# A change to a kernel

A Trainium2 kernel in raw Bass. Each change is traced through the code before it is run; then its result is given, and at the end why.

## The inputs

From the reference program:

~~~python
D_MODEL = 2048
BATCH = 1
SEQ = 256
DEPTH = 2
N_MIXERS = 2
HEAD_DIM = 64
N_HEADS = D_MODEL // HEAD_DIM
SWA_KV_HEADS = 8
SWA_GROUP = N_HEADS // SWA_KV_HEADS
WINDOW = 128
BLOCK = 128
ROPE_THETA = 500000.0
ROT_DIM = HEAD_DIM // 4
D_FF = int(math.ceil((8 * D_MODEL / 3) / 256) * 256)
N_SWA = (DEPTH + 1) // 2
N_FOX = DEPTH // 2
RMS_EPS = 1e-6
kernel_name = "hybrid_swa_sink_fox_swiglu_sandwich"
_drawn_inputs = setup_inputs
def setup_inputs(seed: int = 0) -> dict:
    key = jax.random.key(seed)
    ks = jax.random.split(key, 10)
    f32 = jnp.float32
    x = jax.random.normal(ks[0], (BATCH, SEQ, D_MODEL), f32)
    positions = jnp.broadcast_to(jnp.arange(SEQ, dtype=jnp.int32), (BATCH, SEQ)).astype(jnp.int32)
    norm_gains = 1.0 + 0.05 * jax.random.normal(ks[1], (DEPTH, 4, D_MODEL), f32)
    swa_in_dim = (N_HEADS + 2 * SWA_KV_HEADS) * HEAD_DIM
    swa_w_in = jax.random.normal(ks[2], (N_SWA, D_MODEL, swa_in_dim), f32) * D_MODEL ** -0.5
    swa_sinks = 0.5 * jax.random.normal(ks[3], (N_SWA, N_HEADS), f32)
    swa_w_out = jax.random.normal(ks[4], (N_SWA, N_HEADS * HEAD_DIM, D_MODEL), f32) * (N_HEADS * HEAD_DIM) ** -0.5
    fox_in_dim = 3 * N_HEADS * HEAD_DIM + N_HEADS
    fox_w_in = jax.random.normal(ks[5], (N_FOX, D_MODEL, fox_in_dim), f32) * D_MODEL ** -0.5
    fox_b_f = 2.0 + 0.5 * jax.random.normal(ks[6], (N_FOX, N_HEADS), f32)
    fox_w_out = jax.random.normal(ks[7], (N_FOX, N_HEADS * HEAD_DIM, D_MODEL), f32) * (N_HEADS * HEAD_DIM) ** -0.5
    ffn_w_gate_up = jax.random.normal(ks[8], (DEPTH, D_MODEL, 2 * D_FF), f32) * D_MODEL ** -0.5
    ffn_w_down = jax.random.normal(ks[9], (DEPTH, D_FF, D_MODEL), f32) * D_FF ** -0.5
    return {"x": x, "positions": positions, "norm_gains": norm_gains,
            "swa_w_in": swa_w_in, "swa_sinks": swa_sinks, "swa_w_out": swa_w_out,
            "fox_w_in": fox_w_in, "fox_b_f": fox_b_f, "fox_w_out": fox_w_out,
            "ffn_w_gate_up": ffn_w_gate_up, "ffn_w_down": ffn_w_down}
def setup_inputs(seed=0):
    import zlib
    import numpy as np
    out = dict(_drawn_inputs(seed))
    spreads = {}
    factors = {}
    for name, (base, spread) in spreads.items():
        noise = np.random.default_rng([zlib.crc32(name.encode()), seed]).standard_normal(out[name].shape)
        drawn = base * np.exp(spread * noise) if base else spread * noise
        out[name] = __import__('jax').numpy.asarray(drawn.astype(out[name].dtype))
    for name, factor in factors.items():
        out[name] = (out[name] * factor).astype(out[name].dtype)
    return out
~~~

## The kernel

This version passes the check below. Parts that the changes do not touch are left out, as marked.

~~~python
from contextlib import ExitStack
import concourse.bass as bass
import numpy as np
from concourse import mybir
from concourse.alu_op_type import AluOpType as ALU
F32 = mybir.dt.float32
F32R = mybir.dt.float32r
I32 = mybir.dt.int32
ACT = mybir.ActivationFunctionType
AX = mybir.AxisListType
P = 128
D = 2048
SEQ = 256
NT = SEQ // P
KT = D // P
CH = 512
NC_D = D // CH
DH = 64
NH = D // DH
GH = CH // DH
NG = NH // GH
# ... lines 22 to 31 left out
UT = 16
STEPS = NT * UT
RING = 24
STAGE = 8
PAIR = 2
NSTAGE = STAGE // PAIR
LOOP_UNITS = 3
LT = LOOP_UNITS * UT
SWA_UNITS = 2 + NG
FOX_UNITS = 3 * NG
U_SWA = 0
U_SWA_OUT = U_SWA + SWA_UNITS
U_FFN = [U_SWA_OUT + NC_D, 0]
U_FOX = U_FFN[0] + 3 * FG
U_FOX_OUT = U_FOX + FOX_UNITS
U_FFN[1] = U_FOX_OUT + NC_D
U_END = U_FFN[1] + 3 * FG
STD = dict(tr=4, first=6, every=4, o0=18, qk0=21, o1=26)
LAST = dict(tr=2, first=3, every=3, o0=12, o1=18)
HP = GH // 2
X0_STEPS = (22, 24, 26, 28)
X0_REST_STEPS = (24, 26, 28, 30)
# ... lines 54 to 62 stand in the diff
    if not last:
        return s // UT, s % UT
    if s < 24:
        return s // 12, s % 12
    return (s - 24) // 4, 12 + s % 4
def transposes_in_order():
    number = {}
    def use(*key):
        number[key] = len(number)
    for u in range(SWA_UNITS + 1):
        if u in (1, 3, 4, 5, 6):
            use("qk", {1: 0}.get(u, u - 1), 1)
        if u >= 3:
            use("o", u - 3, 0)
        if u in (0, 2, 3, 4, 5):
# ... lines 78 to 98 stand in the diff
        def sb(name, shape, dt=F32):
            return ctx.enter_context(nc.sbuf_tensor(name, shape, dt))
        def sem(name):
            return ctx.enter_context(nc.semaphore(name))
        ring_hi = sb("ring_hi", [P, RING, CH], F32R)
        ring_lo = sb("ring_lo", [P, RING, CH], F32R)
        stage = sb("stage", [P, STAGE, CH])
        x_sb = sb("x_sb", [P, NT, D])
        a_hi = sb("a_hi", [P, KT, SEQ], F32R)
        a_lo = sb("a_lo", [P, KT, SEQ], F32R)
        ident = sb("ident", [P, P])
# ... lines 110 to 126 left out
        pre_r = sb("pre_r", [P, NT])
# ... lines 128 to 134 left out
        KB = 1024
# ... lines 136 to 138 left out
        def at(name, offset, shape, dt=F32):
            return nc.alloc_sbuf_tensor_at(name, shape, dt, offset=base + offset)
# ... lines 141 to 143 left out
        k_t = at("k_t", 24 * KB, [P, GH // 2, SEQ])
        q_t = at("q_t", 28 * KB, [P, GH // 2, SEQ])
# ... lines 146 to 151 left out
        h_hi = at("h_hi", 0, [P, 4, SEQ], F32R)
        h_lo = at("h_lo", 4 * KB, [P, 4, SEQ], F32R)
        h_sb = at("h_sb", 8 * KB, [P, NT, CH])
        fg_raw = at("fg_raw", 0, [P, KT, NH])
        fg_hi = at("fg_hi", 2 * KB, [P, KT, NH], F32R)
        fg_lo = at("fg_lo", 4 * KB, [P, KT, NH], F32R)
# ... lines 158 to 163 stand in the diff
        bank = [ctx.enter_context(nc.psum_tensor(f"bank{b}", [P, CH], F32)) for b in range(8)]
        main = bank[0:4]
        o_ps, tr_ps = bank[2], bank[3]
        s_ps = bank[4:6]
        xt_ps = bank[6:8]
        x_ps = [bank[b] for b in (6, 7, 4, 5)]
        x_loaded = [sem(f"x_loaded{n}") for n in range(NT * NC_D)]
        gains_loaded, pos_loaded, sinks_loaded, bf_loaded, sinks_turned = (
            sem(n) for n in ("gains_loaded", "pos_loaded", "sinks_loaded", "bf_loaded", "sinks_turned"))
        consts_made, gains_tr, gains_made, trig_step, rope_made = (sem(n) for n in ("consts_made", "gains_tr", "gains_made", "trig_step", "rope_made"))
        ident_made, rope_part = sem("ident_made"), sem("rope_part")
        raw_loaded = [sem(f"raw_loaded{k}") for k in range(NSTAGE)]
        hi_ready, lo_ready, tile_used = sem("hi_ready"), sem("lo_ready"), sem("tile_used")
        proj_done, proj_read, roped = sem("proj_done"), sem("proj_read"), sem("roped")
        tr_done, tr_read = sem("tr_done"), sem("tr_read")
        scored, row_maxed, maxed, exped = sem("scored"), sem("row_maxed"), sem("maxed"), sem("exped")
        pt_done, pt_read, pv_done = sem("pt_done"), sem("pt_read"), sem("pv_done")
        sink_diff, sink_exp, den_added, den_inverted = (sem(n) for n in ("sink_diff", "sink_exp", "den_added", "den_inverted"))
        divided, den_wide = sem("divided"), sem("den_wide")
        ot_hi = [sem(f"ot_hi{t}") for t in range(NT)]
        ot_lo = [sem(f"ot_lo{t}") for t in range(NT)]
        gate_done, gate_read, up_done, hidden = sem("gate_done"), sem("gate_read"), sem("up_done"), sem("hidden")
        ht_done, ht_hi, ht_lo = sem("ht_done"), sem("ht_hi"), sem("ht_lo")
        down_done, y_added, y_squared = sem("down_done"), sem("y_added"), sem("y_squared")
# ... lines 188 to 193 stand in the diff
        zt_read, z_done = sem("zt_read"), sem("z_done")
        fz_dve, fz_act, tri_made, cum_done, cum_made, cum_stored = (sem(n) for n in ("fz_dve", "fz_act", "tri_made", "cum_done", "cum_made", "cum_stored"))
        cum_loaded = [sem(f"cum_loaded{k}") for k in range(4)]
        biased, stored = sem("biased"), sem("stored")
        cum_dram = nc.dram_tensor("cum_scratch", (NH, SEQ), F32, kind="Internal").ap()
        def weights(u, i, pr):
# ... lines 200 to 204 left out
            if u < U_FFN[0]:
                G, half = divmod(pr, 2)
# ... lines 207 to 209 left out
            if u < U_FOX or u >= U_FFN[1]:
                layer = 0 if u < U_FOX else 1
# ... lines 212 to 226 left out
        def gain_row(u):
            if u < U_SWA_OUT:
                return 0
            if U_FOX <= u < U_FOX_OUT:
                return 4
            for layer in range(2):
                if U_FFN[layer] <= u < U_FFN[layer] + 3 * FG and (u - U_FFN[layer]) % 3 < 2:
                    return 4 * layer + 2
# ... lines 235 to 244 stand in the diff
            return slice(n * CH, (n + 1) * CH)
        def whole_program(loop, unit):
# ... lines 247 to 260 left out
        def ffn_part(u):
            for layer in range(2):
                if U_FFN[layer] <= u < U_FFN[layer] + 3 * FG:
                    return (layer, *divmod(u - U_FFN[layer], 3))
            return None
        def attended(u):
            if 3 <= u <= 6:
                return u - 3
            if U_FOX + 3 <= u <= U_FOX_OUT and (u - U_FOX) % 3 == 0:
                return NG + (u - U_FOX) // 3 - 1
            return None
        def pair_step(when, s, k):
            m, rest = divmod(s - when["first"], when["every"])
            return m - k if rest == 0 and 0 <= m - k < HP else None
# ... lines 275 to 281 stand in the diff
            found = []
            if holds_qk(u) and s == (28 if u == U_FOX else 24 if attended(u) is None else STD["qk0"]):
                found.append((u, 0))
            if holds_qk(u - 1) and s == (LAST if u == U_SWA_OUT or u == U_FOX_OUT else STD)["tr"]:
# ... lines 286 to 295 left out
        def wait_swept(eng, u, i, t, n=0):
            ffn = ffn_part(u)
            if t == 1:
                eng.wait_ge(tile_used, UT * u + (4 * (n + 1) if ffn and ffn[2] == 2 else UT) + LT * i)
            elif ffn is None:
                eng.wait_ge(proj_done, mixer_unit(u) + 1 + LOOP_UNITS * i)
            elif ffn[2] < 2:
                eng.wait_ge((gate_done, up_done)[ffn[2]], ffn[0] * FG + ffn[1] + 1 + i)
            else:
                eng.wait_ge(down_done, NC_D * (ffn[0] * FG + ffn[1]) + n + 1 + NC_D * i)
# ... lines 306 to 314 left out
        def _(sp):
            def load_x(t, q):
                sp.dma_start(x_sb[:, t, col(q)], x[0, tok(t), col(q)]).then_inc(x_loaded[2 * q + t], 16)
            def unit(u, i):
                for pr in range(UT // PAIR):
# ... lines 320 to 322 left out
                    slot = pair % NSTAGE
# ... lines 324 to 327 left out
                    if U_SWA_OUT <= u < U_FFN[0]:
                        for a, rows in enumerate(weights(u, i, pr)):
                            sp.dma_start(to[DH * a:DH * (a + 1)], rows).then_inc(raw_loaded[slot], 16)
                    else:
                        sp.dma_start(to, weights(u, i, pr)).then_inc(raw_loaded[slot], 16)
            whole_program(lambda n: sp.Fori(0, n), unit)
            for t in range(NT):
                for q in range(NC_D):
                    sp.wait_ge(x_new, 8 * 3 + 4 * t + q + 1)
                    sp.dma_start(out[0, tok(t), col(q)], x_sb[:, t, col(q)]).then_inc(stored, 16)
            sp.wait_ge(stored, 16 * NT * NC_D)
        @block.scalar
        def _(act):
            act.dma_start(gains_in[:, :], norm_gains.rearrange("l g (k p) -> (l g k) p", p=P)).then_inc(gains_loaded, 16)
            def round_tile(u, i, j):
# ... lines 343 to 346 left out
                if n >= RING:
                    act.wait_ge(tile_used, n - RING + 1 + LT * i)
                row = gain_row(u)
                src = stage[:, n % STAGE, :]
                if row is None:
                    nc.scalar.activation(ring_hi[:, n % RING, :], src, ACT.Identity).then_inc(hi_ready, 1)
                else:
                    nc.scalar.activation(ring_hi[:, n % RING, :], src, ACT.Identity,
                                         scale=g_t[:, row * KT + j:row * KT + j + 1]).then_inc(hi_ready, 1)
            def x_heads(b, t, q):
                n, ps = x_part(b, t, q)
                act.wait_ge(xt_done, n + 1)
                nc.scalar.activation(a_hi[:, 4 * q:4 * q + 4, tok(t)],
                                     ps[:, :].rearrange("p (k m) -> p k m", k=4), ACT.Identity).then_inc(xt_hi, 1)
            def x_squares(b, t):
                act.wait_ge(xt_done, x_part(b, t, NC_D - 1)[0] + 1)
                nc.scalar.activation(y_sb[:, t, :], x_sb[:, t, :], ACT.Square, accum_out=xsq[:, t:t + 1]).then_inc(x_squared, 1)
            def chunk_squares(t, q):
# ... lines 365 to 370 stand in the diff
                    nc.scalar.activation(y_sb[:, t, col(n)], main[t][:, :], ACT.Identity)
                    nc.scalar.activation(main[t][:, :], main[t][:, :], ACT.Square,
                                         accum_out=ssq[:, t, n:n + 1]).then_inc(proj_read, 1)
                    return
                act.wait_ge(pre_rstd, (0 if u < U_FOX else 4) + t + 1)
                if is_v(u):
                    if u > U_FOX + 1:
                        act.wait_ge(pv_done, 2 * (NG + (u - U_FOX) // 3) + 2 * i)
                    dst = v_sb[:, t, :]
                else:
                    before = stg_before(u, t)
                    if before is not None:
                        act.wait_ge(tr_done, before + 1 + TR_LOOP * i)
                    dst = stg[:, t, :]
                src = main[t][:, :]
                if 0 < u < U_FOX and not is_v(u):
                    dst = dst.rearrange("p (h a d) -> p a h d", a=2, d=DH)
                    src = src.rearrange("p (a h d) -> p a h d", a=2, d=DH)
                nc.scalar.activation(dst, src, ACT.Identity, scale=pre_r[:, t:t + 1]).then_inc(proj_read, 1)
# ... lines 390 to 398 left out
            def sink_terms(G, g4):
                if G < NG:
                    act.wait_ge(sink_diff, 2 * G + g4 + 1)
                    nc.scalar.activation(sink_e[:, 4 * g4:4 * g4 + 4, :], sink_e[:, 4 * g4:4 * g4 + 4, :],
                                         ACT.Exp).then_inc(sink_exp, 1)
            def read_spread(G, i, g4):
                act.wait_ge(tr_done, TR[("o", G, g4)] + 1 + TR_LOOP * i)
                first = 4 * (G % NG) + 2 * g4 + 4 * i
                nc.scalar.activation(o_t[:, bass.ds(first, 2), :], tr_ps[:, :].rearrange("p (k m) -> p k m", k=2),
                                     ACT.Identity).then_inc(tr_read, 1)
# ... lines 409 to 415 stand in the diff
                if s == FG_STEPS["split"]:
                    act.wait_ge(fg_loaded, 16)
                    for k in range(KT):
                        nc.scalar.activation(fg_hi[:, k, :], fg_raw[:, k, :], ACT.Identity,
                                             scale=g_t[:, 4 * KT + k:4 * KT + k + 1]).then_inc(fg_hi_made, 1)
# ... lines 421 to 425 left out
            def unit(u, i):
                ffn = ffn_part(u)
                G = attended(u)
                when = LAST if u in (U_SWA_OUT, U_FOX_OUT) else STD
                first_of_ffn = ffn and ffn[1:] == (0, 0)
                for s in range(STEPS):
                    if s == 0 and u > 1 and ffn_part(u - 1) is None:
# ... lines 433 to 444 stand in the diff
                            read_projection(u, i, 0)
                        if U_FOX <= u <= U_FOX + 1:
                            forget_gate(s + STEPS * (u - U_FOX))
                    if G is not None:
# ... lines 449 to 458 left out
                    if ffn:
                        layer, g, part = ffn
                        f = layer * FG + g
                        if part == 1 and s in (0, 2):
                            t = s // 2
                            wait_swept(act, u - 1, i, t)
                            act.wait_ge(pre_rstd, 2 * (2 * layer + 1) + t + 1)
                            if g > 0:
                                act.wait_ge(ht_done, 2 * (f - 1) + t + 1 + 2 * i)
                            nc.scalar.activation(h_sb[:, t, :], main[t][:, :], ACT.Silu,
                                                 scale=pre_r[:, t:t + 1]).then_inc(gate_read, 1)
# ... lines 470 to 512 left out
        def _(dve):
            def rest_tile(u, i, j):
# ... lines 515 to 520 left out
                else:
                    nc.vector.scalar_tensor_tensor(out=lo, in0=src, scalar=g_t[:, row * KT + j:row * KT + j + 1], in1=hi,
                                                   op0=ALU.mult, op1=ALU.subtract).then_inc(lo_ready, 1)
# ... lines 524 to 529 left out
            def x_mean(b, t):
                if b == 0:
                    dve.wait_ge(x_squared, NT * NC_D)
                    nc.vector.tensor_reduce(xsq[:, t:t + 1], ssq[:, t, :], AX.X, ALU.add).then_inc(x_sum, 1)
                    dve.wait_ge(x_sum, t + 1)
                else:
                    dve.wait_ge(x_squared, NT * NC_D + NT * (b - 1) + t + 1)
# ... lines 537 to 543 stand in the diff
                dve.wait_ge(post_sum, 2 * (b - 1) + t + 1)
                nc.vector.tensor_scalar(post_ms[:, t:t + 1], post_ms[:, t:t + 1], 1.0 / D, EPS, ALU.mult, ALU.add).then_inc(post_mean, 1)
# ... lines 546 to 552 stand in the diff
            def residual_sum(b, t, q):
                if q == 0:
                    dve.wait_ge(post_rstd, 2 * (b - 1) + t + 1)
                dve.wait_ge(y_gained, y_gain_count(b, t, q))
                nc.vector.scalar_tensor_tensor(out=x_sb[:, t, col(q)], in0=y_sb[:, t, col(q)], scalar=post_r[:, t:t + 1],
                                               in1=x_sb[:, t, col(q)], op0=ALU.mult, op1=ALU.add).then_inc(x_new, 1)
# ... lines 559 to 567 stand in the diff
                first = 4 * (G % NG) + 2 * g4 + 4 * i
                o = o_t[:, bass.ds(first, 2), :]
                nc.vector.tensor_tensor(o, o_ps[:, :].rearrange("p (k m) -> p k m", k=2), o, ALU.mult).then_inc(divided, 1)
            def masked_max(G, i, m, a):
# ... lines 572 to 580 left out
                else:
                    dve.wait_ge(biased, n - GH * NG + 1 + GH * i)
# ... lines 583 to 591 left out
                nc.vector.tensor_scalar(neg_mx[:, j, :], row_mx[:, j, :], -1.0, None, ALU.mult).then_inc(maxed, 1)
            def read_probabilities(G, i, m, a):
                dve.wait_ge(pt_done, GH * G + 2 * m + a + 1 + GH * i)
                nc.vector.tensor_copy(prob_t[:, a, :], xt_ps[a][:, 0:3 * P]).then_inc(pt_read, 1)
            def sink_difference(G, g4):
                if G < NG:
                    h = GH * G + 4 * g4
                    dve.wait_ge(maxed, h + 4)
                    nc.vector.tensor_tensor(sink_e[:, 4 * g4:4 * g4 + 4, :], neg_mx[:, 4 * g4:4 * g4 + 4, :],
                                            sinks_p[:, h:h + 4].unsqueeze(2).to_broadcast([P, 4, NT]), ALU.add).then_inc(sink_diff, 1)
# ... lines 602 to 612 left out
            def o_rests(layer, kp, t):
                dve.wait_ge(ot_hi[t], 8 * layer + kp + 1)
                nc.vector.tensor_tensor(a_lo[:, 2 * kp:2 * kp + 2, tok(t)], o_t[:, 2 * kp:2 * kp + 2, tok(t)],
                                        a_hi[:, 2 * kp:2 * kp + 2, tok(t)].bitcast(F32), ALU.subtract).then_inc(ot_lo[t], 1)
# ... lines 617 to 641 left out
            def read_cumulated():
                dve.wait_ge(cum_done, 1)
                dve.wait_ge(z_done, 1)
                nc.vector.tensor_scalar(cum_t[:, :], s_ps[0][0:NH, 0:SEQ], -1.0 / SCALE, None, ALU.mult).then_inc(cum_made, 1)
            def unit(u, i):
# ... lines 647 to 649 left out
                for s in range(STEPS):
# ... lines 651 to 675 left out
                        if s in (18, 27):
                            x_mean(b, s // 27)
# ... lines 678 to 688 stand in the diff
                        if s + STEPS * (u - U_FOX) == FG_STEPS["read"]:
                            read_cumulated()
                    if G is not None:
                        m = pair_step(when, s, 0)
                        if m is not None:
# ... lines 694 to 707 left out
                    if ffn:
                        layer, g, part = ffn
                        f = layer * FG + g
                        if (part, s) in ((1, 17), (2, 1)):
# ... lines 712 to 714 left out
                            nc.vector.scalar_tensor_tensor(out=h_sb[:, t, :], in0=main[2 + t][:, :], scalar=pre_r[:, t:t + 1],
                                                           in1=h_sb[:, t, :], op0=ALU.mult, op1=ALU.mult).then_inc(hidden, 1)
                        if (part, s) in ((1, 22), (2, 6)):
                            t = 0 if part == 1 else 1
                            dve.wait_ge(ht_hi, 2 * f + t + 1 + 2 * i)
                            nc.vector.tensor_tensor(h_lo[:, :, tok(t)], xt_ps[t][:, :].rearrange("p (k m) -> p k m", k=4),
                                                    h_hi[:, :, tok(t)].bitcast(F32), ALU.subtract).then_inc(ht_lo, 1)
# ... lines 722 to 728 left out
            def add_y(u, f, i, g, k):
                t, n = divmod(k, NC_D)
                wait_swept(dve, u, i, t, n)
                dst = y_sb[:, t, col(n)]
# ... lines 733 to 795 left out
        def _(pool):
# ... lines 797 to 822 left out
            def rope(u, t):
# ... lines 824 to 833 left out
                nc.gpsimd.tensor_tensor(tmp[:, :, HALF:ROT], v[:, :, 0:HALF], s2, ALU.mult).then_inc(rope_part, 1)
                n = 2 * (2 * r + t)
                pool.wait_ge(rope_part, n + 1)
                nc.gpsimd.tensor_tensor(v[:, :, 0:ROT], v[:, :, 0:ROT], c, ALU.mult).then_inc(rope_part, 1)
                pool.wait_ge(rope_part, n + 2)
                nc.gpsimd.tensor_tensor(v[:, :, 0:ROT], v[:, :, 0:ROT], tmp[:, :, :], ALU.add).then_inc(roped, 1)
            def widen(G, i, g4):
                n = 2 * G + g4
                pool.wait_ge(den_inverted, n + 1 + 2 * i)
                if n > 0:
                    pool.wait_ge(tr_done, TR[("o", G, 0) if g4 else ("o", G - 1, 1)] + 1 + TR_LOOP * i)
                of_heads = rden[:, 4 * g4:4 * g4 + 4, :].rearrange("p j t -> p t j").unsqueeze(3).to_broadcast([P, NT, 4, DH])
                nc.gpsimd.tensor_tensor(rden_w[:, :, :].rearrange("p t (j d) -> p t j d", d=DH), of_heads,
                                        ones[:, 0:1].unsqueeze(2).unsqueeze(3).to_broadcast([P, NT, 4, DH]), ALU.mult).then_inc(den_wide, 1)
            def load_cum(c, i, j):
                pool.dma_start(cum_b[:, j % 4, :], cum_dram[bass.ds(GH * c + j + GH * i, 1), :].to_broadcast([P, SEQ])).then_inc(
                    cum_loaded[j % 4], 16)
            def bias(c, i, j):
                n = GH * c + j
                pool.wait_ge(cum_loaded[j % 4], 16 * (GH // 4 * c + j // 4 + 1) + 16 * (GH // 4) * i)
                pool.wait_ge(pt_done, GH * NG + (n - 3 if j >= 4 else GH * c) + GH * i)
# ... lines 855 to 858 left out
                nc.gpsimd.tensor_tensor(pb[:, 2 * P:3 * P], cb[:, P:SEQ], mask[:, 2, :], ALU.add).then_inc(biased, 1)
                if j + 4 < GH:
                    pool.wait_ge(biased, n + 1 + GH * i)
# ... lines 862 to 868 stand in the diff
            def load_gains(b):
                layer, which = divmod(b - 1, 2)
                pool.dma_start(g_b[:, :], norm_gains[layer, 2 * which + 1, :].partition_broadcast(P)).then_inc(gb_loaded, 16)
            for t in range(NT):
                rstd(pre_ms, pre_r, t, pre_mean, t + 1, pre_rstd)
# ... lines 874 to 883 left out
            for layer in range(2):
                pool.wait_ge(pv_done, 2 * NG * (layer + 1))
                load_gains(2 * layer + 1)
                for b in (2 * layer + 1, 2 * layer + 2):
                    post(b, 0)
                    if b == 2:
                        pool.wait_ge(tile_used, UT * U_FOX)
# ... lines 891 to 898 left out
                if layer == 0:
# ... lines 900 to 907 left out
                    with pool.Fori(0, NG) as c:
# ... lines 909 to 912 left out
                        for g4 in range(2):
                            widen_looped(c, g4)
                        pool.wait_ge(biased, GH * c + GH)
        @block.tensor
        def _(pe):
            def product(dst, hi_a, lo_a, hi_w, lo_w, start, stop):
# ... lines 919 to 924 stand in the diff
                    pe.wait_ge(x_loaded[n], 16)
                else:
# ... lines 927 to 932 left out
            def free_tr(n, i):
                if n >= 1:
                    pe.wait_ge(tr_read, n + TR_LOOP * i)
            def transpose_qk(u, i, t):
# ... lines 937 to 943 stand in the diff
                    last = nc.tensor.transpose(tr_ps[:, k * P:(k + 1) * P], src[:, k * P:(k + 1) * P], ident[:, :])
                last.then_inc(tr_done, 1)
            def spread_denominators(G, i, g4):
                pe.wait_ge(den_wide, 2 * G + g4 + 1 + 2 * i)
                free_tr(TR[("o", G, g4)], i)
                for k in range(2):
                    for t in range(NT):
                        last = nc.tensor.transpose(tr_ps[:, (2 * k + t) * P:(2 * k + t + 1) * P], rden_w[:, t, k * P:(k + 1) * P], ident[:, :])
# ... lines 952 to 959 stand in the diff
                for lo, hi, keys in ((0, P, P), (P, SEQ, SEQ)):
                    for a in range(2):
                        rows = slice(DH * a, DH * (a + 1))
                        last = nc.tensor.matmul(s_ps[a][:, lo:lo + keys], q_t[rows, m, lo:hi], k_t[rows, b, 0:keys], start=True, stop=True)
# ... lines 964 to 974 left out
            def times_v(G, i, m):
# ... lines 976 to 978 left out
                for part, (lo, hi) in enumerate(((0, 2 * P), (2 * P, 3 * P))):
                    for a in range(2):
                        if part == 0:
                            pe.wait_ge(pt_read, n + a + 1 + GH * i)
                        v0 = DH * (2 * G + a) if G < NG else DH * (2 * m + a)
                        dst = o_ps[DH * a:DH * (a + 1), SEQ * (m % 2) + P * part:SEQ * (m % 2 + 1)]
# ... lines 985 to 992 stand in the diff
                    last = nc.tensor.transpose(xt_ps[t][:, k * P:(k + 1) * P], h_sb[:, t, k * P:(k + 1) * P], ident[:, :])
                last.then_inc(ht_done, 1)
            def forget_gate():
                pe.wait_ge(fg_lo_made, KT)
                for k in range(KT):
# ... lines 998 to 1005 left out
            def cumulate():
                pe.wait_ge(fz_dve, 3)
                pe.wait_ge(tri_made, 2)
                dst = s_ps[0]
                nc.tensor.matmul(dst[0:NH, 0:P], fz[:, 4, 0, :], tri[:, :], start=True, stop=True)
                nc.tensor.matmul(dst[0:NH, P:SEQ], fz[:, 4, 0, :], ones[:, :].to_broadcast([P, P]), start=True, stop=False)
                nc.tensor.matmul(dst[0:NH, P:SEQ], fz[:, 4, 1, :], tri[:, :], start=False, stop=True).then_inc(cum_done, 1)
# ... lines 1013 to 1018 left out
            def accumulator(u, i, t, j):
                ffn = ffn_part(u)
                if ffn is None:
                    m = mixer_unit(u)
                    if j == 0:
# ... lines 1024 to 1031 stand in the diff
                if part < 2:
                    n = 2 * part + t
                    if j == 0:
# ... lines 1035 to 1041 stand in the diff
                    if t == 0:
                        pe.wait_ge(gate_read if n < 2 else hidden, 2 * f + n % 2 + 1 + 2 * i)
                    else:
# ... lines 1045 to 1048 left out
            def unit(u, i):
# ... lines 1050 to 1054 left out
                for s in range(STEPS):
# ... lines 1056 to 1059 left out
                    input_block(u, s, t, j, last_order)
                    if down and j == 0:
                        pe.wait_ge(ht_lo, 2 * (ffn[0] * FG + ffn[1]) + t + 1 + 2 * i)
# ... lines 1063 to 1070 stand in the diff
                        if ffn is None:
                            done = proj_done
                        else:
# ... lines 1074 to 1086 left out
                            spread_denominators(G, i, 0)
                        if s == when["o1"]:
                            spread_denominators(G, i, 1)
# ... lines 1090 to 1095 stand in the diff
                            transpose_gates()
                        if s + STEPS * (u - U_FOX) == FG_STEPS["cumulate"]:
                            cumulate()
# ... lines 1099 to 1112 left out
            nc.tensor.transpose(tr_ps[:, 0:P], gains_in[:, :], ident[:, :]).then_inc(gains_tr, 1)
# ... lines 1114 to 1127 left out
~~~

## The check

Each version is built for the chip and then run in the instruction-level simulator with its race detector on. The run must end, and the outputs must be finite and agree with the reference within bounds. A version can fail by a data race, a semaphore race, a deadlock, NaN or inf, wrong values, a read of memory that it has not written, or a refusal by the build. The simulator fills memory that was never written with NaN and refuses most reads of bytes that still belong to an earlier tile.

## Change 1, to the kernel above

~~~diff
--- before.py
+++ after.py
@@ -54,9 +54,11 @@
 X_STEPS = (8, 11, 14, 18)
 X_REST_STEPS = (10, 13, 16, 20)
 FG_STEPS = dict(split=34, gate=42, copy=44, turn=46, z=48, exp=50, log=52, cumulate=56, read=57)
-EARLY_O = {20 + 2 * kp: kp for kp in range(5)}
-LATE_O = {0: [(5, 0), (0, 1)], 2: [(1, 1)], 4: [(2, 1)], 6: [(3, 1)], 8: [(4, 1)], 10: [(5, 1)],
-          20: [(6, 0), (6, 1)], 24: [(7, 0), (7, 1)]}
+EARLY_O = [{20 + 2 * kp: [(kp, 0)] for kp in range(5)},
+           {20 + 2 * kp: [(kp, 0), (kp, 1)] for kp in range(6)}]
+LATE_O = [{0: [(5, 0), (0, 1)], 2: [(1, 1)], 4: [(2, 1)], 6: [(3, 1)], 8: [(4, 1)], 10: [(5, 1)],
+           20: [(6, 0), (6, 1)], 24: [(7, 0), (7, 1)]},
+          {20: [(6, 0), (6, 1)], 24: [(7, 0), (7, 1)]}]
 def step_order(s, first=False, last=False):
     if first:
         return s // 4 % 2, s // 8 * 4 + s % 4
@@ -78,21 +80,14 @@
             use("qk", u, 0)
         if u >= 3:
             use("o", u - 3, 1)
-    for c in range(NG + 1):
-        u = U_FOX + 3 * c
-        if c > 0:
-            use("qk", u - 1, 1)
-            use("o", NG + c - 1, 0)
-        if c < NG:
-            use("qk", u, 0)
-        if c > 0:
-            use("o", NG + c - 1, 1)
-        if c < NG:
-            use("qk", u, 1)
-            use("qk", u + 2, 0)
+    use("qk", U_FOX, 0)
+    use("qk", U_FOX, 1)
+    for c in range(NG):
+        use("o", NG + c, 0)
+        use("o", NG + c, 1)
     return number
 TR = transposes_in_order()
-TR_LOOP = TR[("qk", U_FOX + 6, 0)] - TR[("qk", U_FOX + 3, 0)]
+TR_LOOP = TR[("o", NG + 1, 0)] - TR[("o", NG, 0)]
 def build(nc, x, positions, norm_gains, swa_w_in, swa_sinks, swa_w_out,
           fox_w_in, fox_b_f, fox_w_out, ffn_w_gate_up, ffn_w_down, out):
     with ExitStack() as ctx:
@@ -158,6 +153,8 @@
         tri = at("tri", 6 * KB, [P, P])
         fz = at("fz", 7 * KB, [P, 6, NT, NH])
         cum_t = at("cum_t", 9 * KB, [NH, SEQ])
+        r_wide = at("r_wide", 12 * KB, [P, NT, P])
+        r_row = at("r_row", 47 * KB, [P, SEQ])
         rope_tmp = at("rope_tmp", 41 * KB, [P, GH, ROT])
         gains_in = at("gains_in", 0, [P, P])
         trig = at("trig", 1 * KB, [P, 8, NT, HALF])
@@ -188,6 +185,8 @@
         gb_loaded, post_sum, post_mean, post_rstd = sem("gb_loaded"), sem("post_sum"), sem("post_mean"), sem("post_rstd")
         y_gained, x_new = sem("y_gained"), sem("x_new")
         x_sum = sem("x_sum")
+        r_widened, r_turned, r_spread = sem("r_widened"), sem("r_turned"), sem("r_spread")
+        turned_read = sem("turned_read")
         x_squared, pre_mean, pre_rstd = sem("x_squared"), sem("pre_mean"), sem("pre_rstd")
         xt_done, xt_hi, xt_lo = sem("xt_done"), sem("xt_hi"), sem("xt_lo")
         fg_loaded, fg_hi_made, fg_lo_made, fg_done = sem("fg_loaded"), sem("fg_hi_made"), sem("fg_lo_made"), sem("fg_done")
@@ -235,10 +234,18 @@
             return None
         def mixer_unit(u):
             return u - U_SWA if u < U_FFN[0] else SWA_UNITS + NC_D + u - U_FOX
+        def is_turned(u):
+            return U_FOX < u < U_FOX_OUT and (u - U_FOX) % 3 != 1
+        def reads(u, t):
+            return 2 * sum(1 for v in range(u) if ffn_part(v) is None and not is_turned(v)) + t + 1
+        def reads_loop(u):
+            return 2 if U_FOX + 3 <= u <= U_FOX_OUT - 3 else 0
+        def turned_reads(u, h):
+            return 2 * sum(1 for v in range(u) if is_turned(v)) + h + 1
         def stg_before(u, t):
             if u < U_FOX:
                 return None if u == 0 else TR[("qk", 0 if u == 2 else u - 1, t)]
-            return TR[("qk", 5, t)] if u == U_FOX else TR[("qk", u - (1 if (u - U_FOX) % 3 == 0 else 2), t)]
+            return TR[("qk", 5, t)]
         def tok(t):
             return slice(t * P, (t + 1) * P)
         def col(n):
@@ -275,7 +282,7 @@
         def head_slot(G, m, a):
             return 2 * m + a
         def holds_qk(u):
-            return u in (0, 2, 3, 4, 5) or (U_FOX <= u < U_FOX_OUT and (u - U_FOX) % 3 != 1)
+            return u in (0, 2, 3, 4, 5) or u == U_FOX
         def qk_transposed(u, s):
             if u <= 1:
                 return [(0, t) for t in range(NT) if (u, s) == (1, 14 + 6 * t)]
@@ -365,6 +372,8 @@
                 nc.scalar.activation(y_sb[:, t, col(q)], x_sb[:, t, col(q)], ACT.Square,
                                      accum_out=ssq[:, t, q:q + 1]).then_inc(x_squared, 1)
             def read_projection(u, i, t):
+                if is_turned(u):
+                    return
                 wait_swept(act, u, i, t)
                 n = out_chunk(u)
                 if n is not None:
@@ -409,7 +418,10 @@
             def o_heads(layer, kp, t):
                 G, g4 = divmod(kp, 2)
                 act.wait_ge(divided, 2 * (NG * layer + G) + g4 + 1)
-                wait_swept(act, (U_SWA_OUT, U_FOX_OUT)[layer] - 1, 0, t)
+                if layer == 0:
+                    wait_swept(act, U_SWA_OUT - 1, 0, t)
+                else:
+                    act.wait_ge(tile_used, UT * (U_FOX_OUT - 1) + 2 * kp + 2)
                 nc.scalar.activation(a_hi[:, 2 * kp:2 * kp + 2, tok(t)], o_t[:, 2 * kp:2 * kp + 2, tok(t)],
                                      ACT.Identity).then_inc(ot_hi[t], 1)
             def forget_gate(s):
@@ -433,12 +445,15 @@
                         read_projection(u - 1, i, 1)
                     if u == 0 and s in (4, 10):
                         read_projection(0, i, s // 10)
-                    if u + 1 in (U_SWA_OUT, U_FOX_OUT) and s in EARLY_O:
-                        o_heads(0 if u < U_FOX else 1, EARLY_O[s], 0)
+                    if u + 1 in (U_SWA_OUT, U_FOX_OUT):
+                        layer = 0 if u < U_FOX else 1
+                        for kp, t in EARLY_O[layer].get(s, ()):
+                            o_heads(layer, kp, t)
                     if ffn is None:
                         if u in (U_SWA_OUT, U_FOX_OUT):
-                            for kp, t in LATE_O.get(s, ()):
-                                o_heads(0 if u < U_FOX else 1, kp, t)
+                            layer = 0 if u < U_FOX else 1
+                            for kp, t in LATE_O[layer].get(s, ()):
+                                o_heads(layer, kp, t)
                             if s == 28:
                                 read_projection(u, i, 0)
                         elif u > 0 and s == 16:
@@ -537,7 +552,7 @@
                 nc.vector.tensor_scalar(pre_ms[:, t:t + 1], xsq[:, t:t + 1], 1.0 / D, EPS, ALU.mult, ALU.add).then_inc(pre_mean, 1)
             def y_mean(b, t):
                 if b % 2:
-                    dve.wait_ge(proj_read, 2 * mixer_unit((U_FFN[0] if b == 1 else U_FFN[1]) - 1) + t + 1)
+                    dve.wait_ge(proj_read, reads((U_FFN[0] if b == 1 else U_FFN[1]) - 1, t))
                 else:
                     dve.wait_ge(y_squared, 8 * (b // 2 - 1) + 4 * t + 4)
                 nc.vector.tensor_reduce(post_ms[:, t:t + 1], ssq[:, t, :], AX.X, ALU.add).then_inc(post_sum, 1)
@@ -546,7 +561,7 @@
             def y_gain(b, t, q):
                 dve.wait_ge(gb_loaded, 16 * b)
                 if b % 2:
-                    dve.wait_ge(proj_read, 2 * mixer_unit((U_FFN[0] if b == 1 else U_FFN[1]) - NC_D + q) + t + 1)
+                    dve.wait_ge(proj_read, reads((U_FFN[0] if b == 1 else U_FFN[1]) - NC_D + q, t))
                 else:
                     dve.wait_ge(y_squared, 8 * (b // 2 - 1) + 4 * t + q + 1)
                 nc.vector.tensor_tensor(y_sb[:, t, col(q)], y_sb[:, t, col(q)], g_b[:, col(q)], ALU.mult).then_inc(y_gained, 1)
@@ -559,9 +574,22 @@
             def read_transposed(u, i, t):
                 n = TR[("qk", u, t)]
                 dve.wait_ge(tr_done, n + 1 + TR_LOOP * i)
-                is_k = u in (0, U_FOX) or (u > U_FOX and (u - U_FOX) % 3 == 0)
-                dst = k_t if is_k else q_t
+                dst = k_t if u in (0, U_FOX) else q_t
                 nc.vector.tensor_copy(dst[:, :, tok(t)], tr_ps[:, :].rearrange("p (k m) -> p k m", k=GH // 2)).then_inc(tr_read, 1)
+            def widen_rstd():
+                for t in range(NT):
+                    dve.wait_ge(pre_rstd, 4 + t + 1)
+                    last = nc.vector.tensor_copy(r_wide[:, t, :], pre_r[:, t:t + 1].to_broadcast([P, P]))
+                last.then_inc(r_widened, 1)
+            def read_rstd():
+                dve.wait_ge(r_turned, 1)
+                nc.vector.tensor_copy(r_row[:, :], xt_ps[0][:, 0:SEQ]).then_inc(r_spread, 1)
+            def read_turned(u, i, h):
+                wait_swept(dve, u, i, h)
+                dve.wait_ge(r_spread, 1)
+                dst = k_t if (u - U_FOX) % 3 == 0 else q_t
+                nc.vector.tensor_tensor(dst[:, 2 * h:2 * h + 2, :], main[h][:, :].rearrange("p (k m) -> p k m", k=2),
+                                        r_row[:, :].unsqueeze(1).to_broadcast([P, 2, SEQ]), ALU.mult).then_inc(turned_read, 1)
             def divide_output(G, i, g4):
                 dve.wait_ge(tr_read, TR[("o", G, g4)] + 1 + TR_LOOP * i)
                 dve.wait_ge(pv_done, 2 * G + g4 + 1 + 2 * i)
@@ -678,11 +706,21 @@
                     if ffn is None:
                         for v, t in qk_transposed(u, s):
                             read_transposed(v, i, t)
-                        if u + 1 in (U_SWA_OUT, U_FOX_OUT) and s in EARLY_O:
-                            o_rests(0 if u < U_FOX else 1, EARLY_O[s], 0)
+                        if u == U_FOX + 1 and s == 3:
+                            widen_rstd()
+                        if u == U_FOX + 1 and s == 9:
+                            read_rstd()
+                        if is_turned(u) and s == (20 if G is not None else 17):
+                            read_turned(u, i, 0)
+                        if is_turned(u - 1) and s == 1:
+                            read_turned(u - 1, i, 1)
+                        if u + 1 in (U_SWA_OUT, U_FOX_OUT):
+                            layer = 0 if u < U_FOX else 1
+                            for kp, t in EARLY_O[layer].get(s, ()):
+                                o_rests(layer, kp, t)
                         if u in (U_SWA_OUT, U_FOX_OUT):
                             layer = 0 if u < U_FOX else 1
-                            for kp, t in LATE_O.get(s, ()):
+                            for kp, t in LATE_O[layer].get(s, ()):
                                 o_rests(layer, kp, t)
                         if U_FOX <= u <= U_FOX + 1:
                             forget_gate(s + STEPS * (u - U_FOX))
@@ -862,7 +900,7 @@
                     load_cum(c, i, j + 4)
             def widen_looped(c, g4):
                 pool.wait_ge(den_inverted, 2 * NG + g4 + 1 + 2 * c)
-                pool.wait_ge(tr_done, TR[("o", NG, 0)] + 1 + TR_LOOP * c if g4 else TR[("qk", U_FOX + 2, 0)] + 1 + TR_LOOP * c)
+                pool.wait_ge(tr_done, TR[("o", NG, g4)] + TR_LOOP * c)
                 of_heads = rden[:, 4 * g4:4 * g4 + 4, :].rearrange("p j t -> p t j").unsqueeze(3).to_broadcast([P, NT, 4, DH])
                 nc.gpsimd.tensor_tensor(rden_w[:, :, :].rearrange("p t (j d) -> p t j d", d=DH), of_heads,
                                         ones[:, 0:1].unsqueeze(2).unsqueeze(3).to_broadcast([P, NT, 4, DH]), ALU.mult).then_inc(den_wide, 1)
@@ -919,6 +957,14 @@
                 nc.tensor.matmul(dst, hi_a, hi_w, start=start, stop=False)
                 nc.tensor.matmul(dst, hi_a, lo_w, start=False, stop=False)
                 return nc.tensor.matmul(dst, lo_a, hi_w, start=False, stop=stop)
+            def turned_product(dst, half, j, slot):
+                for k in range(2):
+                    w = slice((2 * half + k) * P, (2 * half + k + 1) * P)
+                    out_k = dst[:, k * SEQ:(k + 1) * SEQ]
+                    nc.tensor.matmul(out_k, ring_hi[:, slot, w], a_hi[:, j, :], start=j == 0 and k == 0, stop=False)
+                    nc.tensor.matmul(out_k, ring_hi[:, slot, w], a_lo[:, j, :], start=False, stop=False)
+                    last = nc.tensor.matmul(out_k, ring_lo[:, slot, w], a_hi[:, j, :], start=False, stop=j == KT - 1 and k == 1)
+                return last
             def transpose_x(b, t, q):
                 n, ps = x_part(b, t, q)
                 if b == 0:
@@ -937,7 +983,7 @@
                 if u < U_FOX:
                     pe.wait_ge(roped, 2 * max(u - 1, 0) + t + 1)
                 else:
-                    pe.wait_ge(proj_read, 2 * mixer_unit(u) + t + 1 + 6 * i)
+                    pe.wait_ge(proj_read, reads(u, t))
                 free_tr(TR[("qk", u, t)], i)
                 src = stg[:, t, :]
                 for k in range(GH // 2):
@@ -952,8 +998,12 @@
                 last.then_inc(tr_done, 1)
             def scores(G, i, m):
                 n = GH * G + 2 * m
-                if m == 0:
-                    pe.wait_ge(tr_read, TR[("qk", qk_unit(G), 1)] + 1 + TR_LOOP * i)
+                if m == 0 and G < NG:
+                    pe.wait_ge(tr_read, TR[("qk", 2 + G, 1)] + 1)
+                elif m == 0:
+                    if G == NG:
+                        pe.wait_ge(tr_read, TR[("qk", U_FOX, 1)] + 1)
+                    pe.wait_ge(turned_read, turned_reads(U_FOX + 3 * (G - NG) + 2, 1) + 4 * i)
                 if n >= 2:
                     pe.wait_ge(row_maxed, n + GH * i)
                 b = G if G < NG else m
@@ -985,8 +1035,11 @@
                         last = nc.tensor.matmul(dst, v_sb[:, part, v0:v0 + DH], prob_t[:, a, lo:hi], start=part == 0, stop=part == 1)
                 if m % 2:
                     last.then_inc(pv_done, 1)
-            def qk_unit(G):
-                return 2 + G if G < NG else U_FOX + 3 * (G - NG) + 2
+            def turn_rstd():
+                pe.wait_ge(r_widened, 1)
+                for t in range(NT):
+                    last = nc.tensor.transpose(xt_ps[0][:, tok(t)], r_wide[:, t, :], ident[:, :])
+                last.then_inc(r_turned, 1)
             def hidden_transposes(f, i, t):
                 pe.wait_ge(hidden, 2 * f + t + 1 + 2 * i)
                 for k in range(4):
@@ -1024,8 +1077,10 @@
                         if u == U_FOX:
                             pe.wait_ge(y_added, 8 * (FG - 1) + 4 + t + 1)
                             pe.wait_ge(y_squared, 4 + t + 1)
+                        elif is_turned(u - 1):
+                            pe.wait_ge(turned_read, turned_reads(u - 1, t) + 4 * i)
                         elif m > 0:
-                            pe.wait_ge(proj_read, 2 * (m - 1) + t + 1 + 6 * i)
+                            pe.wait_ge(proj_read, reads(u - 1, t) + reads_loop(u) * i)
                     return main[t]
                 layer, g, part = ffn
                 f = layer * FG + g
@@ -1035,7 +1090,7 @@
                         if g > 0:
                             pe.wait_ge(y_added, 8 * (f - 1) + 4 + n + 1 + 8 * i)
                         elif part == 0:
-                            pe.wait_ge(proj_read, 2 * mixer_unit(U_FFN[layer] - 1) + t + 1)
+                            pe.wait_ge(proj_read, reads(U_FFN[layer] - 1, t))
                     return main[n]
                 n = j // 4
                 if j % 4 == 0:
@@ -1063,8 +1118,11 @@
                     dst = accumulator(u, i, t, j)
                     a_h, a_l, k = (h_hi, h_lo, j % 4) if down else (a_hi, a_lo, j)
                     n_k = 4 if down else KT
-                    last = product(dst[:, :], a_h[:, k, tok(t)], a_l[:, k, tok(t)], ring_hi[:, n % RING, :], ring_lo[:, n % RING, :],
-                                   k == 0, k == n_k - 1)
+                    if is_turned(u):
+                        last = turned_product(dst, t, j, n % RING)
+                    else:
+                        last = product(dst[:, :], a_h[:, k, tok(t)], a_l[:, k, tok(t)], ring_hi[:, n % RING, :], ring_lo[:, n % RING, :],
+                                       k == 0, k == n_k - 1)
                     if t == 1:
                         last.then_inc(tile_used, 1)
                     elif k == n_k - 1:
@@ -1090,6 +1148,8 @@
                     if ffn is None:
                         for v, t in qk_transposed(u, s):
                             transpose_qk(v, i, t)
+                        if u == U_FOX + 1 and s == 6:
+                            turn_rstd()
                         if s + STEPS * (u - U_FOX) == FG_STEPS["gate"]:
                             forget_gate()
                         if s + STEPS * (u - U_FOX) == FG_STEPS["turn"]:
~~~

### Trace

1. Hunks in order.
   - `EARLY_O` and `LATE_O` become per-layer lists.
   - `transposes_in_order` keeps two "qk" uses in FOX, then o pairs; `TR_LOOP` becomes 2.
   - New buffers `r_wide` (12 KB, 1 KB long) and `r_row` (47 KB, 1 KB long); four semaphores.
   - Helpers `is_turned`, `reads`, `reads_loop`, `turned_reads`; `stg_before` and `holds_qk` narrowed.
   - ACT: `read_projection` skips turned units; `o_heads` waits differently for layer 1.
   - DVE: `y_mean`, `y_gain` counts; `widen_rstd`, `read_rstd`, `read_turned`.
   - Pool: `widen_looped` wait.
   - PE: `turned_product`, `turn_rstd` (bank 6), waits in `transpose_qk`, `scores`, `accumulator`.

2. Which units turn? NG is 4, so U_FOX_OUT = U_FOX+12. Turned offsets are 2, 3, 5, 6, 8, 9, 11: seven units, 14 `turned_read` increments. Offset 0 stays on the old path; 1, 4, 7, 10 are V.

3. Is the arithmetic of `turned_product` right? lhsT is `ring_hi[:, slot, w]`, 128 by 128; rhs is `a_hi[:, j, :]`, 128 by 256; the output is half a bank, 256 columns. Half 0 covers weight columns 0-255 in `main[0]`, half 1 covers 256-511 in `main[1]`. The result [feature, token] goes to `dst[:, 2 * h:2 * h + 2, :]`, the layout the old transpose of block k produced. The token scale moves from the partition to `r_row`, which varies along the free axis. All agree.

4. Does the second region start clean with `start=j == 0 and k == 0`? The Trainium skill (PSUM) says a first_mm matmul clears written bits over the whole 2 KiB bank in its quadrants, and a later matmul without it overwrites where the bit is clear. M is 128, so all four quadrants are cleared; at j=0, k=1 the first matmul overwrites columns 256-511, and the next ones add. Only k=1 carries stop, which that page says has no observable effect. Sound.

5. Are both token halves of `a_hi` and `a_lo` present when a turned unit begins? The first is U_FOX+2. PE has already run U_FOX over both t and every j, which consumed those tiles.

6. Who frees `main[t]`? At U_FOX+2 PE waits `reads(U_FOX+1, t)`. At U_FOX+3 it waits `turned_reads(U_FOX+2, t)` = t+1, plus 4i; at U_FOX+4, 2+t+1+4i; at U_FOX+5, `reads(U_FOX+4, t)+2i`. A trip of three units has two turned and one V unit, hence 4 and 2 increments. At U_FOX_OUT six turned units precede U_FOX+11, giving 13 and 14, and 14 exist. The counts match first, middle and last trips.

7. Can `k_t` be overwritten while scores still read it? U_FOX+3 computes the next K while it attends. DVE runs the max for pairs at s=6, 10, 14, 18 and reads half 0 at s=20, after those waits on scores in its own queue. Half 1 is written at s=1 of the next unit. `q_t` is written at s=17 of a unit without attention and at s=1 of the attending one, before scores at s=6 (s=3 for the last). `scores` waits `turned_reads(U_FOX + 3 * (G - NG) + 2, 1) + 4 * i`: 2 for G=NG, 14 for the last. The old K of U_FOX is covered by the extra `tr_read` wait.

8. Does `read_turned` see finished banks and `r_row`? `wait_swept` uses `proj_done` for h=0 and the full `tile_used` for h=1. `dve.wait_ge(r_spread, 1)` closes the same-engine read after write. One input is PSUM, the other SBUF, which is legal on VectorE.

9. Is the rstd row built safely? `widen_rstd` at U_FOX+1, s=3 waits `pre_rstd` 5 and 6. Only its second copy increments; the skill makes VectorE strict FIFO, and ACT's unsignalled y_sb write before the signalled Square has the same form. PE transposes at s=6 after `r_widened`; DVE copies at s=9 after `r_turned`. No cycle appears: the PE work before s=6 needs DVE only up to s=4 at most.

10. Is bank 6 free at that point? Its earlier contents were activation transposes, read to make `a_hi`/`a_lo`, which the PE already consumed in U_FOX. A later probability transpose follows scores, which wait on `turned_read`, itself after `r_spread`. The gate matmul at step 42 is different: `pe.wait_ge(fg_lo_made, KT)` belongs to the split at 34, before the row copy at 41, and does not imply `r_spread`. Its destination bank is left out. If it were bank 6, nothing printed would order it.

11. Are the shared byte ranges free? `h_sb` ends at 12 KB and `cum_t` at 10 KB; `k_t` starts at 24 KB, rope scratch is at 41 KB. The other arena names and the arena's size are left out, so 12-13 KB and 47-48 KB cannot be fully confirmed.

12. The tr_ps numbering: with S uses before FOX, the qk pair is S and S+1, o(NG,0) is S+2, o(NG,1) is S+3, then two per group. `widen_looped` waits S+2+2c and S+3+2c, meaning the previous reader of `rden_w` is done. `free_tr` waits for the preceding tr_ps read. `stg_before(U_FOX)` still names ("qk", 5, t).

13. Do early output heads clobber `a_hi`? The last turned unit reads both token halves in its second sweep, and `tile_used` reaches UT*(U_FOX_OUT-1)+2kp+2 after j=2kp+1 there. That covers both overwritten blocks, lo products included. kp up to 5 needs group 2, attended at U_FOX+9. Per-t order stays 0..7 in kp. ACT waits at s=20+2kp for PE step 17+2kp, whose tiles are already in the ring: no hang.

14. Do the shrunken `proj_read` totals strand a wait? Printed users in FOX and later go through `reads`; `y_mean`, `y_gain` and the FFN's first accumulator match. Uses before U_FOX are unchanged.

15. Weighing: everything printed closes. The riskiest new access is overwriting `a_hi` for both token halves while the last turned unit sweeps it, closed by `act.wait_ge(tile_used, UT * (U_FOX_OUT - 1) + 2 * kp + 2)`. What remains is the unseen gate bank and arena ranges, where a race would be the likely form. The forecast is a pass.

Verdict before the run: it passes the check (chance of passing: 77 in 100).

### Result

The version passed the check. It also gave the right result on a Trainium2 chip.

## Why change 1 passed

A near version failed with a data race:

~~~text
RaceCondition: Single-core race (core 0)
WRITE(a_hi) without proper synchronization with prior op READ(a_hi) which is PE instruction #6616, but this WRITE is only synchronized with PE instructions through #6610.
Prior Instruction I-12462 :  PE Matmult out=[dt.float32@bank1_set+256:[[512, 128], [1, 256]]] in=[dt.float32r@a_hi_set+768:[[4096, 128], [1, 256]], dt.float32r@ring_lo_set+1920:[[12288, 128], [1, 128]]] start_tensor_calc=False stop_tensor_calc=False tile_size=(128, 128) tile_position=(0, 0)  update:S[tile_used]++1
[cut]
~~~

From that version to this one (the hunks that bear on the fault; 2 others are left out):

~~~diff
--- before.py
+++ after.py
@@ -55,7 +55,9 @@
 X_REST_STEPS = (10, 13, 16, 20)
 FG_STEPS = dict(split=34, gate=42, copy=44, turn=46, z=48, exp=50, log=52, cumulate=56, read=57)
-EARLY_O = {20 + 2 * kp: kp for kp in range(5)}
-LATE_O = {0: [(5, 0), (0, 1)], 2: [(1, 1)], 4: [(2, 1)], 6: [(3, 1)], 8: [(4, 1)], 10: [(5, 1)],
-          20: [(6, 0), (6, 1)], 24: [(7, 0), (7, 1)]}
+EARLY_O = [{20 + 2 * kp: [(kp, 0)] for kp in range(5)},
+           {20 + 2 * kp: [(kp, 0), (kp, 1)] for kp in range(6)}]
+LATE_O = [{0: [(5, 0), (0, 1)], 2: [(1, 1)], 4: [(2, 1)], 6: [(3, 1)], 8: [(4, 1)], 10: [(5, 1)],
+           20: [(6, 0), (6, 1)], 24: [(7, 0), (7, 1)]},
+          {20: [(6, 0), (6, 1)], 24: [(7, 0), (7, 1)]}]
 def step_order(s, first=False, last=False):
     if first:
@@ -417,5 +419,8 @@
                 G, g4 = divmod(kp, 2)
                 act.wait_ge(divided, 2 * (NG * layer + G) + g4 + 1)
-                wait_swept(act, (U_SWA_OUT, U_FOX_OUT)[layer] - 1, 0, t)
+                if layer == 0:
+                    wait_swept(act, U_SWA_OUT - 1, 0, t)
+                else:
+                    act.wait_ge(tile_used, UT * (U_FOX_OUT - 1) + 2 * kp + 2)
                 nc.scalar.activation(a_hi[:, 2 * kp:2 * kp + 2, tok(t)], o_t[:, 2 * kp:2 * kp + 2, tok(t)],
                                      ACT.Identity).then_inc(ot_hi[t], 1)
~~~

The riskiest access is `o_heads` overwriting `a_hi` while the last turned unit, `U_FOX_OUT - 1`, still sweeps it. `turned_product` reads `a_hi[:, j, :]`, both token halves, in both sweeps. The half-0 sweep no longer finishes the use of `tok(0)`.

The near version kept `wait_swept(act, (U_SWA_OUT, U_FOX_OUT)[layer] - 1, 0, t)`. For t = 0 that waits only on `proj_done`, after the first sweep. The message's read fits the second sweep: `bank1`, `a_hi` offset 768 (j = 3), 256 columns, and `ring_lo` offset 1920 = 3·512 + 384 (slot 3, block 3, so half 1, k = 1), with `tile_used` raised. The write is ordered only through #6610, six matmuls earlier, hence the end of j = 2. The writer is not printed; likely it is kp = 1, t = 0, covering blocks 2 and 3.

This version waits `tile_used` at `UT * (U_FOX_OUT - 1) + 2 * kp + 2`: for kp = 1 that is base + 4, after j = 3, for either t. The ordinary `product` read only `tok(t)`, so `proj_done` sufficed in the starting kernel. The deciding rule, that the overwrite must wait for the last read, comes from the code and the message.

The trace in hindsight. The forecast was right. Step 13 decided it: block 2kp+1 ends at second-sweep step 17+2kp, and the new `tile_used` count covers both token halves; step 15 named that wait as the riskiest point, which the near version's race bears out. Steps 10 and 11 rested on left-out lines, the gate's destination bank and the arena's other ranges. The pass shows no fault there in this run, though the bank itself remains unprinted. The recounts hold: seven turned units, 14 `turned_read` increments, 13 and 14 awaited at `U_FOX_OUT`, and the row copy at step 41 before the gate at 42.

To carry over. When a matmul's operands swap so that each sweep reads the whole activation block instead of one token half, recheck every wait that freed a half after its own sweep: the overwrite must wait for the last sweep's read of that block.
